# A change to a kernel

A Trainium2 kernel in raw Bass. Each change is traced through the code before it is run; then its result is given, and at the end why.

## The inputs

From the reference program:

~~~python
D_MODEL = 1024
BATCH = 1
SEQ = 256
DEPTH = 2
GRID_W = 64
CTX_LEN = 256
HEAD_DIM = 64
ROPE_THETA = 10000.0
NORM_EPS = 1e-6
NEG_INF = -1e30
SWA_HEADS = 8
SWA_KV_HEADS = 2
WINDOW = 128
BLOCK = 128
RWKV_HEADS = 8
RWKV_WIDTH = RWKV_HEADS * HEAD_DIM
DECAY_LORA = 64
AAA_LORA = 64
GATE_LORA = 128
RWKV_GN_EPS = 64e-5
DIFF_HEADS = 4
DIFF_V_DIM = 2 * HEAD_DIM
DIFF_SUBLN_EPS = 1e-5
N_BRANCHES = 3
D_FF = 2816
N_EXPERTS = 8
TOP_K = 2
D_FF_EXPERT = 3584
MOE_BLOCK = 128
N_DENSE = (DEPTH + 1) // 2
N_MOE = DEPTH // 2
SWA_Q = SWA_HEADS * HEAD_DIM
SWA_KV = SWA_KV_HEADS * HEAD_DIM
RWKV_SPLITS = (RWKV_WIDTH, RWKV_WIDTH, RWKV_WIDTH, DECAY_LORA, DECAY_LORA, AAA_LORA, AAA_LORA, GATE_LORA)
RWKV_COLS = 3 * RWKV_WIDTH + 2 * DECAY_LORA + 2 * AAA_LORA + GATE_LORA
DIFF_QK = DIFF_HEADS * 2 * HEAD_DIM
DIFF_V = DIFF_HEADS * DIFF_V_DIM
IN_SPLITS = (SWA_Q, SWA_KV, SWA_KV, RWKV_COLS, DIFF_QK, DIFF_QK, DIFF_V, N_BRANCHES * D_MODEL)
~~~

The reference program's inputs, by name, type and shape:

~~~text
x: float32 [1, 256, 1024]
c: float32 [1, 1024]
ctx: float32 [1, 256, 1024]
c_ctx: float32 [1024]
ada_w: float32 [2, 1024, 6144]
ada_b: float32 [2, 6144]
pre_mix_g: float32 [2, 1024]
post_mix_g: float32 [2, 1024]
pre_ffn_g: float32 [2, 1024]
post_ffn_g: float32 [2, 1024]
w_in: float32 [2, 1024, 7296]
swa_sink: float32 [2, 8]
rwkv_mu_prev: float32 [2, 1920]
rwkv_mu_next: float32 [2, 1920]
rwkv_w0: float32 [2, 2, 512]
rwkv_w_up: float32 [2, 2, 64, 512]
rwkv_a0: float32 [2, 2, 512]
rwkv_a_up: float32 [2, 2, 64, 512]
rwkv_g_up: float32 [2, 128, 512]
rwkv_k_k: float32 [2, 512]
rwkv_k_a: float32 [2, 512]
rwkv_r_k: float32 [2, 8, 64]
rwkv_lnx_g: float32 [2, 512]
rwkv_lnx_b: float32 [2, 512]
diff_lambda: float32 [2, 4, 64]
diff_subln_g: float32 [2, 128]
proj_swa: float32 [2, 512, 1024]
proj_rwkv: float32 [2, 512, 1024]
proj_diff: float32 [2, 512, 1024]
w_out: float32 [2, 1024, 1024]
ffn_w_gate: float32 [1, 1024, 2816]
ffn_w_up: float32 [1, 1024, 2816]
ffn_w_down: float32 [1, 2816, 1024]
router_w: float32 [1, 1024, 8]
moe_w_gate: float32 [1, 8, 1024, 3584]
moe_w_up: float32 [1, 8, 1024, 3584]
moe_w_down: float32 [1, 8, 3584, 1024]
~~~

## The kernel

This version passes the check below. Parts that the changes do not touch are left out, as marked.

~~~python
import math
from contextlib import ExitStack
import numpy as np
import concourse.bass as bass
from concourse import mybir
D = 1024
T = 512
SEQ = 256
KT = D // 128
HD = 64
CH = 64
NCH = T // CH
# ... lines 13 to 16 left out
NE = 8
# ... lines 18 to 23 left out
BWD = [3, 2, 1, 0, 7, 6, 5, 4]
# ... lines 25 to 50 left out
    eye = np.eye(128, dtype=f)
# ... lines 52 to 56 left out
    two = lambda g: np.stack([g(0), g(1)], 1).astype(f)
    masks = [two(lambda d: later[d](c, r))]
# ... lines 59 to 65 left out
    masks = np.concatenate([np.stack(masks, 1).reshape(128, -1), stacked], 1).astype(f)
# ... lines 67 to 80 left out
M_STRICT_T, M_LEVEL, M_PAIR_T = 0, 1, 7
class Ring:
    def __init__(self, banks, full, free):
        self.banks, self.full, self.free = banks, full, free
        self.made = self.taken = self.due = 0
        self.jobs = {}
# ... lines 87 to 90 left out
        self.taken = self.starts[name]
# ... lines 92 to 94 left out
    def done(self, name=None):
        self.made += 1
        self.jobs[name] = self.made
    def take(self):
        self.taken += 1
        return self.banks[(self.taken - 1) % len(self.banks)]
# ... lines 101 to 122 left out
        self.done, self.copied = sem(name + "_half_products"), sem(name + "_halves_copied")
# ... lines 124 to 126 left out
        self.weights, self.banks = {}, {}
# ... lines 128 to 135 left out
def trunk(nc, io, out):
# ... lines 137 to 142 left out
    with ctx:
# ... lines 144 to 148 left out
        AT = sb("AT", [128, KT, T])
        SLOTS, SLOT = 3, 4096
        WR = sb("WR", [128, SLOTS, SLOT])
        YA = sb("YA", [128, 4, T])
        YB = sb("YB", [128, 4, T])
        YC = sb("YC", [128, 4, T])
# ... lines 155 to 163 left out
        RS = sb("RS", [128, 2, T])
# ... lines 165 to 181 left out
        eye, swap, blk, ones = tb("eye"), tb("swap"), tb("blk"), tb("ones")
        masks = tb("masks").rearrange("p (m d c) -> p m d c", m=8, d=2)
        stacked = tb("stacked").rearrange("p (d c) -> p d c", d=2)
        def area(at, n, w=T):
            return ar[:, at:at + n * w].rearrange("p (n w) -> p n w", n=n)
        Rr, Rk, Rv, Rkk = area(0, 4), area(2048, 4), area(4096, 4), area(6144, 4)
# ... lines 188 to 193 left out
        Sst, bonus_tmp = tail[0], tail[7]
# ... lines 195 to 198 left out
        MV = HTf[:, 0:3072].rearrange("p (b n w) -> p b n w", b=2, n=3)
        LTs = [HTf[:, 3072 + 512 * b:3584 + 512 * b] for b in range(2)]
# ... lines 201 to 238 left out
        CAP, NB = 96, 3
        WIDE = (512, 384)
# ... lines 241 to 274 left out
        banks = [ctx.enter_context(nc.psum_tensor(f"bank{i}", [128, 512], f32))[:, :] for i in range(8)]
        A = Ring(banks[0:3], sem("a_full"), sem("a_free"))
        V_ = Ring(banks[3:6], sem("v_full"), sem("v_free"))
        S = Ring(banks[6:8], sem("s_full"), sem("s_free"))
# ... lines 279 to 374 left out
        def chunk(*parts, to=chunks):
            at, res = 0, []
# ... lines 377 to 382 left out
        for l in range(2):
# ... lines 384 to 421 left out
            else:
                for e in range(NE):
# ... lines 424 to 428 left out
                    for s_ in range(2):
                        n = WIDE[s_]
                        rows = io["moe_w_down"][0, e, 4 * WIDE[0] * s_:4 * WIDE[0] * s_ + 4 * n, :]
                        for c in range(n // 128):
                            chunk(rows.rearrange("(c g p) n -> p c g n", g=4, p=128)[:, c, :, :], to=expert_chunks)
# ... lines 434 to 439 left out
        last = [WR[:, (len(chunks) - i) % SLOTS, :] for i in (3, 2, 1)]
        roomy = [last[0], last[1], last[2], ar[:, 0:SLOT], ar[:, SLOT:2 * SLOT],
                 AT[:, :, :].rearrange("p k t -> p (k t)")]
        W1 = Stream(expert_chunks, [sem(f"expert_weights_in_{i}") for i in range(len(roomy))], roomy)
        W2 = Stream(expert_chunks * 2, [sem(f"overflow_weights_in_{i}") for i in range(len(roomy))], roomy)
        landed, arrive, release = W.landed, W.arrive, W.release
        def lent_tiles(l):
# ... lines 447 to 454 stand in the diff
        def pair(x, q, h):
            return x[64 * h:64 * h + 64, 64 * q:64 * q + 64]
        def items(l):
            qbs = range(2 if l else 0, 4)
            return ([("s", u, qb) for u in range(4) for qb in qbs] + [("d", h, qb) for h in range(4) for qb in qbs])
# ... lines 460 to 469 left out
        def _(pe):
            seen = Seen()
            pe.wait_ge(vectors_in, 16)
            def mm(o, lhsT, rhs, first, last):
                return pe.matmul(o, lhsT, rhs, start=first, stop=last)
            def ada_product(l, j, ring=S):
                first = l == 0 and j < 4
# ... lines 477 to 573 left out
            def halved(h, p, first=None, beside=None):
                x, y, z = [b[:, 0:H] for b in h.banks[p]]
                first_sum = 0 if h.tokens_first else 4 * p
                def product(out, lhs, rhs, opened=False):
                    for k in range(h.K):
                        one, two = lhs[:, k, :], rhs(k)
                        if h.tokens_first:
                            one, two = two[:, 128 * p:128 * p + 128], one
# ... lines 582 to 586 left out
                if first:
                    pe.wait_ge(*first)
# ... lines 589 to 594 left out
                pe.wait_ge(h.copied, h.copies * p + 1)
# ... lines 596 to 603 left out
                pe.wait_ge(h.copied, h.copies * p + 2)
                product(x, h.weight_sum(p, 2), lambda k: h.token_sum(2, k), True)
                pe.wait_ge(h.copied, h.copies * p + 3)
# ... lines 607 to 688 left out
            def narrow(bank, lhs, rhs, opened=False, more=False, crossed=False):
                for q, h in hq:
                    last = pe.matmul(pair(bank, q, 1 - h if crossed else h), lhs(q, h), rhs(q, h),
                                     start=not (opened or (more and q)), stop=not more, skip_group_check=opened or more)
                return last
            def compact(x):
                return lambda q, h: pair(x, q, h)
            def swapped(x):
# ... lines 697 to 704 stand in the diff
                    for h in range(2):
                        bank.append(V_.claim())
                        pe.wait_ge(V_.free, V_.due)
                        V_.done(("against", l, i, n + h))
                    for q in (n, n + 1):
                        for h in range(2):
                            rows = slice(64 * h, 64 * h + 64)
                            last = mm(bank[h][:, 192 * (q - n):192 * (q - n) + 192].rearrange("p (n w) -> p n w", n=3),
# ... lines 713 to 727 stand in the diff
                def level(i, n, beside=None):
                    if n:
# ... lines 730 to 769 stand in the diff
                def y_bank(i):
                    bank = V_.claim()
                    pe.wait_ge(V_.free, V_.due)
# ... lines 773 to 786 stand in the diff
                                    pe.matmul(pair(bank, q, h), pair(Sst, q, h), pair(MV[:, i % 2, 1, :], q, h),
# ... lines 788 to 806 stand in the diff
                        if bank is None:
                            bank = y_bank(i)
                        narrow(bank, lambda q, h: UV[:, q, h, :], lambda q, h: PB[:, q, h, 64:128],
                               opened=i > 0).then_inc(V_.full, 1)
                def state(i):
                    bank = V_.claim()
                    pe.wait_ge(V_.free, V_.due)
                    narrow(bank, lambda q, h: PB[:, q, h, 128:192], lambda q, h: UV[:, q, h, :]).then_inc(V_.full, 1)
                    V_.done(("state", l, i))
                def bonus(i):
                    bank = V_.claim()
                    pe.wait_ge(V_.free, V_.due)
                    pe.wait_ge(bonus_ready, seen(bonus_ready))
                    mm(bank, blk, bonus_tmp, True, True).then_inc(V_.full, 1)
                    V_.done(("bonus", l, i))
# ... lines 822 to 828 stand in the diff
                        S.done(("gram", l, i, what))
                pe.wait_ge(*landed())
                w = arrive().rearrange("p (k n) -> p k n", k=KT)
                for j in range(4):
                    bank = V_.claim()
                    pe.wait_ge(V_.free, V_.due)
                    for k in range(KT):
# ... lines 836 to 839 left out
                        if k == 4 and j >= 2:
                            inverse_doubled(0, j - 2)
                        last = mm(bank, w[:, k, 128 * j:128 * j + 128], AT[:, k, :], k == 0, k == KT - 1)
                    last.then_inc(V_.full, 1)
                    V_.done(("v", l, j))
                    if j:
                        level(0, j - 1)
# ... lines 847 to 883 stand in the diff
            def group_statistic(l, what, j):
                c0 = C0s[l]
                pe.wait_ge(to_pe_v, seen(to_pe_v))
                ring = V_ if what == "mean" else A
                bank = ring.claim()
                pe.wait_ge(ring.free, ring.due)
                src = YA[:, j, c0:T] if what == "mean" else tmpO[j % 2][:, c0:T]
                last = mm(bank[:, c0:T], blk, src, True, True)
                last.then_inc(ring.full, 1)
                ring.done(("gn" + what, l, j))
# ... lines 894 to 899 left out
            def attention_inputs(l):
# ... lines 901 to 904 left out
                feature_major(w8(arrive(), 512), 4, c0, A, ("qs", l), beside=lambda i: beside_queries(l, i))
# ... lines 906 to 925 left out
                for n in range(2):
                    pe.wait_ge(*landed())
                    if l == 0 or n == 1:
# ... lines 929 to 932 left out
                        at = landed()
# ... lines 934 to 956 left out
                at = landed()
                pe.wait_ge(*at)
# ... lines 959 to 989 left out
            def attention(l):
# ... lines 991 to 993 left out
                def beside(i):
# ... lines 995 to 1045 left out
                def values(n):
# ... lines 1047 to 1087 left out
            def merge(l):
# ... lines 1089 to 1095 left out
                if l == 0:
                    for p in range(4):
                        GATE.banks[p] = (A.banks[p % 2], A.banks[2], A.banks[2])
                        if p % 2 == 0:
                            at = landed()
                            pe.wait_ge(*at)
# ... lines 1102 to 1135 left out
                if l == 0:
# ... lines 1137 to 1139 left out
                    for p in range(4):
                        if p % 2 == 0:
                            at = landed()
                            pe.wait_ge(*at)
# ... lines 1144 to 1205 left out
            def ffn(l):
# ... lines 1207 to 1239 left out
                for p in range(4):
                    DOWN.weights[p] = []
                    for f in range(2):
                        at = landed()
# ... lines 1244 to 1267 left out
            def moe(l):
                ranked()
                two = []
                for k in range(KT):
                    if k % 4 == 0:
                        two = [A.claim()]
# ... lines 1274 to 1303 left out
            def experts(p, A, V_, S, W, used):
                def gather(e):
                    pe.wait_ge(to_pe_v, seen(to_pe_v))
                    for n in range(2):
                        bank = S.claim()
                        pe.wait_ge(S.free, S.due)
                        for t in ((0, 1), (2,))[n]:
                            at = 256 * (t % 2)
                            for b in range(2):
                                rows = Atok[:, b, :].rearrange("p (k g i) -> p g k i", g=4, i=32)
# ... lines 1314 to 1328 left out
                def combine(e, piece):
                    ring = (A, V_)[e % 2]
                    pe.wait_ge(ring.free, ring.jobs[("y", p, e, 1)])
                    two = []
# ... lines 1333 to 1336 left out
                    for d in range(2):
                        c = 128 * (2 * piece + d)
                        for y in range(2):
                            for h in range(2):
                                rows = slice(64 * h, 64 * h + 64)
# ... lines 1342 to 1345 left out
                def beside(e, name, s_, c):
# ... lines 1347 to 1377 left out
                def down(e, ring):
# ... lines 1379 to 1383 left out
                    for c in range(7):
# ... lines 1385 to 1387 left out
                        if c in (0, 4):
                            pe.wait_ge(turned_in, 2 * NB * (first + e) + NB * s_ + NB)
# ... lines 1390 to 1411 left out
                first = NE * max(0, p - 1)
                tokens_in, turned_in = gathered_in[p > 0], hidden_in[p > 0]
                gather(0)
                for e in range(NE):
                    gate, up = (A, V_) if e % 2 == 0 else (V_, A)
                    pe.wait_ge(tokens_in, first + e + 1)
# ... lines 1418 to 1432 left out
        def _(act):
# ... lines 1434 to 1437 left out
            def a(ins, s, wait=False):
                own[s.name] = own.get(s.name, 0) + 1
                ins.then_inc(s, 1)
                if wait:
                    act.wait_ge(s, own[s.name])
            def f(out, in_, func, **k):
                return act.activation(out, in_, func, **k)
            def free(ins, name=None):
                ins.then_inc(A.free, 1)
                if name is not None:
                    marks[name] = A.taken
# ... lines 1449 to 1457 left out
            def shifts(c0, m, tiles=range(KT)):
                for k in tiles:
                    for s in range(c0 // SEQ, 2):
                        act.wait_ge(at_scaled, seen(at_scaled))
                        ins = f(AT[:, k, SEQ * s:SEQ * s + SEQ], AT[:, k, SEQ * s:SEQ * s + SEQ], ACT.Identity,
                                bias=mods[:, m + k, s:s + 1])
                    a(ins, at_ready)
            def ada():
# ... lines 1466 to 1468 left out
                act.wait_ge(S.free, S.jobs[("sums", "first")])
# ... lines 1470 to 1473 left out
            def halves_copied(h, p, part, between=None):
# ... lines 1475 to 1477 left out
                for n, bank, at in ((1, x, 0), (3, x, 1), (4, z, 2)):
                    act.wait_ge(h.done, 7 * p + n)
                    f(part[:, H * at:H * at + H], bank, ACT.Copy).then_inc(h.copied, 1)
                    if between:
                        between(n)
            def halves_out(h, MO, SQ, part):
                for p in range(4):
# ... lines 1485 to 1491 left out
                    f(MO[:, 2 * p + 1, 0:H], x, ACT.Copy).then_inc(h.copied, 1)
# ... lines 1493 to 1523 left out
            def decays(l, i, d):
# ... lines 1525 to 1527 left out
                inc = slice(1, CW) if d == 0 else slice(0, CH)
                exc = slice(0, CH) if d == 0 else slice(1, CW)
# ... lines 1530 to 1533 left out
                c = i if d == 0 else BWD[i]
                for j in range(4):
                    f(key_rate[:, d, j, :], Ra[:, d, j, CH * c:CH * c + CH], ACT.Identity, scale=V(l, "k_a", j),
                      bias=cv1[:, j:j + 1])
                f(eS[:, i % 4, 0, qs], Rc[:, d, :, c, 32], ACT.Exp, scale=-KAPPA)
                a(f(eS[:, i % 4, 1, qs], CC[:, qs, CH if d == 0 else 0], ACT.Exp, scale=-KAPPA), decayed)
            def recurrence(l):
                PB, UV, X, XT, T1, G = lent_tiles(l)
                def copied(x, bank):
# ... lines 1543 to 1570 stand in the diff
                act.wait_ge(A.full, A.taken)
                if j:
                    act.wait_ge(to_act, seen(to_act))
                free(f(RS[:, 0, c0:T], bank[:, c0:T], ACT.Sqrt, bias=cvec[:, 1:2]), ("gnroot", l, j))
            def attention_inputs(l):
                c0 = C0s[l]
                for n, (dst, c) in enumerate([(Qs[:, j, :], c0) for j in range(4)] + [(Ks[:, 0, :], 0)] +
                                             [(Qd[:, j, :], c0) for j in range(4)] +
                                             [(Kd[:, j, :], 0) for j in range(4)]):
                    if n >= (5, 9)[l]:
# ... lines 1581 to 1583 left out
                        else:
                            act.wait_ge(qk.done, 7 * p + 7)
                            f(dst[:, 0:H], qk.banks[p][0][:, 0:H], ACT.Copy).then_inc(qk.copied, 1)
                    else:
                        bank = A.take()
                        act.wait_ge(A.full, A.taken)
                        free(f(dst[:, c:T], bank[:, c:T], ACT.Copy))
# ... lines 1591 to 1600 left out
                for p in range(2):
                    halves_copied(val, p, value_part)
                    act.wait_ge(val.done, 7 * p + 7)
                    f(Vt[:, p, 384:640], val.banks[p][0][:, 0:H], ACT.Copy).then_inc(val.copied, 1)
                act.wait_ge(lam_in, seen(lam_in))
                a(f(cvec[:, 4:6], cvec[:, 4:6], ACT.Exp), lam_out)
            def attention(l):
                its = items(l)
                c0 = C0s[l]
                for n in range(len(its) + 1):
# ... lines 1611 to 1624 left out
                    if n >= 1:
# ... lines 1626 to 1629 left out
                        for c in range(2 if kind == "s" else 1):
                            bank = PT.take()
                            act.wait_ge(PT.full, PT.taken)
                            f(PTb[:, c, 0:nk], bank[:, 0:nk], ACT.Copy).then_inc(PT.free, 1)
# ... lines 1634 to 1687 left out
            def ffn(l):
# ... lines 1689 to 1692 left out
                for j in range(1, FT // 2):
                    c = j - 1
                    for g in range(2):
# ... lines 1696 to 1698 left out
                        for n, (bank, at) in enumerate(((x, 0), (z, 2), (x, 1))):
                            act.wait_ge(half_done[g], 7 * c + n + 1)
                            f(part[g][:, H * at:H * at + H], bank, ACT.Copy).then_inc(half_copied[g], 1)
# ... lines 1702 to 1737 left out
            def experts(p, A, V_, S):
# ... lines 1739 to 1741 left out
                for e in range(NE):
# ... lines 1743 to 1752 left out
                    for y in range(2):
                        bank = full(gate, ("y", p, e, y))
                        f(Ysb[:, y, :], bank[:, :], ACT.Copy).then_inc(gate.free, 1)
# ... lines 1756 to 1764 left out
        def _(dve):
# ... lines 1766 to 1768 left out
            def v(ins, s=None, wait=True):
                s = s or chain[0]
                own[s.name] = own.get(s.name, 0) + 1
                ins.then_inc(s, 1)
                if wait:
                    dve.wait_ge(s, own[s.name])
            def vf(ins, wait=True):
                ins.then_inc(V_.free, 1)
                if wait:
                    dve.wait_ge(V_.free, V_.taken)
            TT, TS, STT = dve.tensor_tensor, dve.tensor_scalar, dve.scalar_tensor_tensor
# ... lines 1780 to 1790 left out
            def ada_turned(l, j, ring=S):
                bank = ring.take()
                dve.wait_ge(ring.full, ring.taken)
                TT(mods[:, 4 * j:4 * j + 4, :], columns_turned(l, j, bank),
                   V(l, "ada_b")[:, 4 * j:4 * j + 4].unsqueeze(2).to_broadcast([128, 4, 2]), ALU.add).then_inc(ring.free, 1)
# ... lines 1796 to 1818 left out
            def diagonal(i, r, c0):
# ... lines 1820 to 1823 left out
                v(TT(diag[i].rearrange("p (b t) -> p b t", b=4)[:, b, :], eye.unsqueeze(1).to_broadcast([128, n, 128]),
                     r[:, b].unsqueeze(2).to_broadcast([128, n, 128]), ALU.mult), diag_ready, wait=False)
# ... lines 1826 to 1829 left out
            def first_pair(j):
                job = A.jobs[("ada", 0, j)]
                dve.wait_ge(A.full, job)
                two = slice(2 * j, 2 * j + 2)
                turned = columns_turned(0, j, A.banks[(job - 1) % 3])
                TT(mods[:, 0:16, :].rearrange("p (m k) s -> p m k s", m=2)[:, :, two, :],
                   turned.rearrange("p (m k) s -> p m k s", m=2),
                   V(0, "ada_b")[:, 0:16].rearrange("p (m k) -> p m k", m=2)[:, :, two].unsqueeze(3)
                   .to_broadcast([128, 2, 2, 2]), ALU.add).then_inc(A.free, 1)
# ... lines 1839 to 1894 left out
            def logit_weights():
# ... lines 1896 to 1903 left out
                v(TT(logit_cols[:, 3:19], logit_cols[:, 3:19], eye[:, 104:120], ALU.add), wait=False)
                v(dve.tensor_copy(swr[:, 2, :, 8:16], rwt), swr_ready)
            def shift_columns():
                bank = V_.take()
                dve.wait_ge(V_.full, V_.taken)
                v(dve.tensor_copy(shift_rows, bank[:, 1:2].to_broadcast([128, 128])), shift_rows_ready, wait=False)
# ... lines 1910 to 1980 left out
            def select(e):
                for b in range(2):
                    r = rt[:, b, :]
                    ins = TS(Psel[:, e % 2, b, :], tb("iota")[:, 0:CAP], r[:, 56 + e:57 + e], r[:, 16 + e:17 + e],
                             ALU.is_equal, ALU.mult)
                    v(ins, chain[0] if b == 0 else to_pe_v, wait=False)
# ... lines 1987 to 1995 left out
            def output_weights(h, p):
                for at in h.weights[p]:
                    dve.wait_ge(*at[0:2])
# ... lines 1999 to 2005 left out
            def halves_added(h, p, out11, out22, out12, part, middle=None):
                x, y, z = [b[:, 0:H] for b in h.banks[p]]
                p1, p12, p2 = [part[:, H * i:H * i + H] for i in range(3)]
                dve.wait_ge(h.copied, h.copies * p + 1)
# ... lines 2010 to 2013 left out
                dve.wait_ge(h.copied, h.copies * p + 3)
# ... lines 2015 to 2018 left out
            def halves_joined(h, p, which, old, MO, part):
# ... lines 2020 to 2025 left out
                dve.wait_ge(h.copied, 4 * p + 4)
                v(TT(HM[which][:, f2, a], old[:, f2, a], MO[:, f2, a], ALU.mult), hm_ready, wait=False)
            def shifted(l, n):
# ... lines 2029 to 2033 left out
                x2 = x.rearrange("p (s t) -> p s t", s=2)
                b2 = bank[:, :].rearrange("p (s t) -> p s t", s=2)
                v(STT(x2[:, :, 1:SEQ], b2[:, :, 0:SEQ - 1], V(l, "mu_p", n), x2[:, :, 1:SEQ], ALU.mult, ALU.add))
                ins = STT(x2[:, :, 0:SEQ - 1], b2[:, :, 1:SEQ], V(l, "mu_n", n), x2[:, :, 0:SEQ - 1], ALU.mult,
# ... lines 2038 to 2044 left out
            def recurrence_inputs(l):
# ... lines 2046 to 2056 left out
                def scans(n):
# ... lines 2058 to 2060 left out
                    for c in range(NCH):
# ... lines 2062 to 2066 left out
                        ins = dve.tensor_tensor_scan(o, onesw, i_, 0.0, ALU.mult, ALU.add)
                        v(ins, dve_step if c < NCH - 1 else scanned, wait=False)
# ... lines 2069 to 2090 left out
            def bonus_keys(l, j):
                t = bonus_tmp
                v(TT(t, Ra[:, 0, j, :], Ra[:, 1, j, :], ALU.add))
                v(TS(t, t, V(l, "k_a", j), cv2[:, j:j + 1], ALU.mult, ALU.add), wait=False)
# ... lines 2095 to 2099 left out
            def bonus_out(j):
                bank = V_.take()
                dve.wait_ge(V_.full, V_.taken)
                STT(YC[:, j, :], bank[:, :], 64.0, Rv[:, j, :], ALU.mult, ALU.mult).then_inc(V_.free, 1)
# ... lines 2104 to 2110 left out
            def by_direction(x, i, width, first=0, count=CH):
                p, d, j = x.ap[0], x.ap[1], x.ap[2]
                at = x.offset + width * i + first
                return bass.AP(x.tensor, at, [list(p), [d[0] + width * (BWD[i] - i), 2], [j[0], 4], [1, count]])
            def centre(l, i):
                rows = Rc.rearrange("p d j c w -> p d j (c w)")
                middle = by_direction(rows, i, CW, 32, 1)
                v(TT(CC.rearrange("p (d j) w -> p d j w", d=2), by_direction(rows, i, CW, 0, CW),
                     middle.to_broadcast([128, 2, 4, CW]), ALU.subtract), centred, wait=False)
# ... lines 2120 to 2123 left out
            def rates_in(l, i):
                dve.wait_ge(decayed, seen(decayed, 2))
                b = i % 2
                v(TT(per_d(BK[b][:, :, 0:64]), both(Rkk, i), by_direction(Ra, i, CH), ALU.mult), wait=False)
                v(TT(per_d(BK[b][:, :, 64:128]), both(Rk, i), key_rate, ALU.mult))
            def operands(l, i):
                b = i % 2
                for d in range(2):
                    qs = slice(4 * d, 4 * d + 4)
                    v(STT(per_q(MV[:, b, 0, :])[:, qs, :], Rkk[:, :, tokens(i, d)], -1.0, per_q(E2)[:, qs, :], ALU.mult,
                          ALU.mult), wait=False)
                scaled = BK[b].rearrange("p q (n w) -> p q n w", n=2)
                v(TT(scaled, scaled, per_q(E3).unsqueeze(2).to_broadcast([128, 8, 2, 64]), ALU.mult), operands_ready,
                  wait=False)
            def responses(l, i):
                v(TT(per_d(per_q(MV[:, i % 2, 1, :])), both(Rr, i), per_d(per_q(E1)), ALU.mult), responses_ready,
                  wait=False)
            def recurrence(l):
                PB, UV, X, XT, T1, G = lent_tiles(l)
                eyes = MV[:, 0, 2, :]
                def dq(x):
                    return x.rearrange("p (d q w) -> p d q w", d=2, q=4)
                def mk(m):
                    return masks[:, m, :, :].unsqueeze(2).to_broadcast([128, 2, 4, CH])
                def step_product(bank):
# ... lines 2149 to 2156 stand in the diff
                    LT = LTs[i % 2]
                    dve.copy_predicated(dq(LT), mk(M_STRICT_T).bitcast(u32), step_product(bank)).then_inc(S.free, 1)
                    dve.wait_ge(S.free, S.taken)
                    v(TT(dq(XT[0]), dq(LT), mk(M_PAIR_T), ALU.mult), inverse_ready, wait=False)
                def kept(i, n0, n1):
                    for n in range(n0, n1):
                        bank = V_.take()
                        dve.wait_ge(V_.full, V_.taken)
                        q, h = n // 2 * 2, n % 2
                        TT(PB[:, q:q + 2, h, :], bank[:, 0:384].rearrange("p (q w) -> p q w", q=2),
                           stacked[:, q // 4, :].unsqueeze(1).to_broadcast([128, 2, 192]), ALU.mult).then_inc(V_.free, 1)
                def emitted(i):
                    bank = V_.take()
                    dve.wait_ge(V_.full, V_.taken)
                    for d in range(2):
                        c = tokens(i, d)
                        ins = TT(YA[:, :, c], bank[:, 256 * d:256 * d + 256].rearrange("p (q w) -> p q w", q=4),
                                 YA[:, :, c], ALU.add)
                    ins.then_inc(V_.free, 1)
                def state(i):
# ... lines 2177 to 2181 left out
                    if i == 0:
                        v(TT(per_q(Sst), per_q(bank[:, :]), scale, ALU.mult), state_ready)
                        dve.sem_inc(V_.free, 1)
                    else:
                        TT(Sst, bank[:, :], Sst, ALU.add).then_inc(V_.free, 1)
                        dve.wait_ge(V_.free, V_.taken)
                        v(TT(per_q(Sst), per_q(Sst), scale, ALU.mult), state_ready, wait=False)
                centre(l, 0)
                for b in range(2):
                    for h in range(2):
                        rows = slice(64 * h, 64 * h + 64)
                        v(dve.tensor_copy(per_q(MV[rows, b, 2, :]), eye[rows, rows].unsqueeze(1).to_broadcast([64, 8, CH])),
# ... lines 2194 to 2196 left out
                for x in (X[0], LTs[0], LTs[1]):
                    v(dve.tensor_copy(x, eyes), wait=False)
                shifted(l, 8)
                responses(l, 0)
                S.begin(("steps", l))
                dve.wait_ge(dve_step, own[dve_step.name])
# ... lines 2203 to 2246 stand in the diff
                        bonus_in(l, i)
                emitted(NCH - 1)
            def recurrence_output(l):
                c0 = C0s[l]
                dve.wait_ge(V_.free, V_.taken)
# ... lines 2252 to 2259 left out
                for j in range(4):
                    bank = V_.take()
# ... lines 2262 to 2275 left out
            def attention_inputs(l):
# ... lines 2277 to 2281 left out
                def rope(n):
                    x, half = rope_tiles[n][:, SEQ:T], rtmp[:, 0, 0:SEQ]
                    if n < (5, 9)[l]:
                        kind, at = (("qs", 0), ("ks", 4), ("qd", 5))[(n >= 4) + (n >= 5)]
                        dve.wait_ge(A.free, A.jobs[((kind, l), n - at)])
# ... lines 2287 to 2332 left out
            def attention(l):
                its = items(l)
                c0 = C0s[l]
                def maxima(n):
# ... lines 2337 to 2339 left out
                    for c in range(2):
# ... lines 2341 to 2347 left out
                        v(dve.tensor_reduce(st[:, n % 4, c, 0:1], bank[:, 0:nk], AX.X, ALU.max), wait=c > 0)
# ... lines 2349 to 2410 left out
            def merge(l):
# ... lines 2412 to 2416 left out
                def diff_scaled(j):
                    dve.wait_ge(AE.free, marks[("dfroot", l, j)])
                    v(dve.reciprocal(RS[:, 1, c0:T], RS[:, 0, c0:T]), to_act)
                    ins = STT(YC[:, j, c0:T], YC[:, j, c0:T], cvec[:, 7:8], RS[:, 1, c0:T], ALU.mult, ALU.mult)
# ... lines 2421 to 2559 left out
            def experts(p, A, V_, S):
# ... lines 2561 to 2563 left out
                def weigh(e):
                    for b in range(2):
                        r = rt[:, b, :]
                        for y, (n, c0, c1) in enumerate(((2, 0, 64), (4, 64, 96))):
                            ins = TS(Pw[:, b, 128 * y:128 * y + 128].rearrange("p (n c) -> p n c", n=n),
# ... lines 2569 to 2571 left out
                def gathered(e):
                    x = XE[:, e % 2, :, :, :]
                    for n in range(2):
                        bank = full(S, ("gather", p, e, n))
                        for t in ((0, 1), (2,))[n]:
                            ins = dve.transpose(x[:, t, :, :].rearrange("p k s -> p (k s)"), bank[:, 256 * (t % 2):256 * (t % 2) + 256])
# ... lines 2578 to 2719 left out
def kernel(**inputs):
# ... lines 2721 to 2724 left out
    io = {n: nc.dram_tensor("in_" + n, a.shape, mybir.dt.float32, kind="ExternalInput").ap() for n, a in arrays.items()}
# ... lines 2726 to 2729 left out
~~~

## The check

Each version is built for the chip and then run in the instruction-level simulator with its race detector on. The run must end, and the outputs must be finite and agree with the reference within bounds. A version can fail by a data race, a semaphore race, a deadlock, NaN or inf, wrong values, a read of memory that it has not written, or a refusal by the build. The simulator fills memory that was never written with NaN and refuses most reads of bytes that still belong to an earlier tile. The race detector takes semaphore waits and drains, with what follows from them, as order. Queue order serves between TensorE's matmuls and transposes, except in the row-tile case below; on another engine it does not order a compute instruction's write after an earlier compute instruction's read, whatever the distance. It also counts as data races, when nothing orders them, two engines on one PSUM bank and 32-partition quadrant, reads included; two matmuls from different row tiles of one tiling mode into one bank and quadrant; and two Pool instructions in which different Q7 cores both read or both write the same 16 partitions, the cores being counted from each operand's start partition. A wait on an engine's compute instruction covers its earlier compute instructions. Most reads of SBUF or PSUM bytes last written under another tensor's name are refused, padding included.

## Change 1, to the kernel above

~~~diff
--- before.py
+++ after.py
@@ -447,8 +447,15 @@
             x, x2 = [WR[:, i, :] for i in lent[l]]
             return (x[:, 0:3072].rearrange("p (q h w) -> p q h w", q=8, h=2),
                     x[:, 3072:4096].rearrange("p (q h w) -> p q h w", q=8, h=2),
-                    [x2[:, 512 * n:512 * n + 512] for n in (1, 0)], [x2[:, 512 * n:512 * n + 512] for n in (3, 2)],
+                    [x2[:, 512 * n:512 * n + 512] for n in (1, 0)], [x2[:, 512 * n:512 * n + 512] for n in (3, 2, 6)],
                     x2[:, 2048:2560], x2[:, 2560:3072])
+        def level_banks(i, n):
+            return [banks[(0, 1, 6)[(5 * i + n + m) % 3]] for m in range(2)]
+        def grown_bank(i, n):
+            return banks[(0, 1, 6)[(5 * i + n + 2) % 3]]
+        def turned_bank(i, n):
+            return banks[(0, 1, 6)[(5 * i + n) % 3]]
+        solved_bank, gram_bank = banks[2], banks[7]
         C0s = (0, SEQ)
         LAM = [0.8 - 0.6 * math.exp(-0.3 * l) for l in range(2)]
         hq = [(q, h) for q in range(8) for h in range(2)]
@@ -697,8 +704,6 @@
                 return lambda q, h: pair(x, q, 1 - h)
             def recurrence(l):
                 PB, UV, X, XT, T1, G = lent_tiles(l)
-                grown, grown_turned, level_bank, gram_bank = banks[0], banks[1], banks[6], banks[7]
-                two = (banks[2], banks[7])
                 def against(i, n):
                     b = i % 2
                     bank = []
@@ -713,15 +718,18 @@
                                       BK[b][rows, q, :], MV[rows, b, :, 64 * q:64 * q + 64], True, True)
                             if q == n + 1:
                                 last.then_inc(V_.full, 1)
-                def values_turned(i):
-                    for h in range(2):
+                def value_turned(i, q, h):
+                    c = CH * (i if q < 4 else BWD[i])
+                    last = mm(pair(gram_bank, q, h), Rv[64 * h:64 * h + 64, q % 4, c:c + CH],
+                              eye[64 * h:64 * h + 64, 64 * h:64 * h + 64], True, True)
+                    if q == 7:
+                        last.then_inc(A.full, 1)
                         A.done(("vt", l, i, h))
-                    for q, h in hq:
-                        c = CH * (i if q < 4 else BWD[i])
-                        last = mm(two[h][64:128, 64 * q:64 * q + 64], Rv[64 * h:64 * h + 64, q % 4, c:c + CH],
-                                  eye[64 * h:64 * h + 64, 64 * h:64 * h + 64], True, True)
-                        if q == 7:
-                            last.then_inc(A.full, 1)
+                def solve(i, q, h):
+                    last = mm(pair(solved_bank, q, 1 - h), pair(XT[2], q, 1 - h), pair(G, q, 1 - h), True, True)
+                    if q == 7:
+                        last.then_inc(A.full, 1)
+                        A.done(("U", l, i, h))
                 def gram(i, what, bank, q, h):
                     ba, aa = BK[i % 2][64 * h:64 * h + 64, q, 0:64], pair(MV[:, i % 2, 0, :], q, h)
                     return mm(pair(bank, q, h), *((aa, ba) if what == "X" else (ba, aa)), True, True)
@@ -730,40 +738,51 @@
                         pe.wait_ge(A.free, A.jobs[("X", l, i, n - 1)])
                     else:
                         pe.wait_ge(inverse_ready, seen(inverse_ready))
-                    S.done(("T1", l, i, n))
+                        if i:
+                            pe.wait_ge(A.free, A.jobs[("G", l, i - 1)])
+                    if beside == "solve":
+                        pe.wait_ge(A.free, A.jobs[("XT", l, i - 1, 4)])
                     if beside == "X":
                         pe.wait_ge(operands_ready, seen(operands_ready))
                         pe.wait_ge(A.free, A.jobs[("vt", l, i, 1)])
                     if beside == "LT":
                         pe.wait_ge(S.free, S.jobs[("gram", l, i + 1, "X")])
                     for q in range(8):
+                        bank = level_banks(i, n)[q // 4]
                         for h in range(2):
-                            ins = mm(pair(level_bank, q, 1 - h if n else h), pair(LTs[i % 2], q, h),
-                                     pair(X[n > 0], q, h), True, True)
-                            if (q, h) == (7, 1):
-                                ins.then_inc(S.full, 1)
-                        if beside:
-                            for h in range(2):
+                            ins = mm(pair(bank, q, 1 - h if n else h), pair(LTs[i % 2], q, h), pair(X[n > 0], q, h), True, True)
+                        if q % 4 == 3:
+                            ins.then_inc(S.full, 1)
+                            S.done(("T1", l, i, n, q // 4))
+                        for h in range(2 if beside else 0):
+                            if beside == "solve":
+                                solve(i - 1, q, h)
+                            elif beside == "values":
+                                value_turned(i, q, h)
+                            else:
                                 last = gram(i + 1, beside, gram_bank, q, h)
-                    if beside:
+                    if beside in ("X", "LT"):
                         last.then_inc(S.full, 1)
                         S.done(("gram", l, i + 1, beside))
                 def inverse_doubled(i, n):
-                    pe.wait_ge(S.free, S.jobs[("T1", l, i, n)])
+                    x, t1 = (swapped(XT[1]), swapped(T1)) if n else (compact(XT[0]), compact(T1))
                     if n:
                         pe.wait_ge(A.free, A.jobs[("XT", l, i, n - 1)])
-                    x, t1 = (swapped(XT[1]), swapped(T1)) if n else (compact(XT[0]), compact(T1))
+                    elif i:
+                        pe.wait_ge(A.free, A.jobs[("XT", l, i - 1, 4)])
                     if n < 4:
                         A.done(("X", l, i, n))
                     A.done(("XT", l, i, n))
                     for q in range(8):
+                        if q % 4 == 0:
+                            pe.wait_ge(S.free, S.jobs[("T1", l, i, n, q // 4)])
                         if n < 4:
                             for h in range(2):
-                                ins = mm(pair(grown, q, h), x(q, h), t1(q, h), True, True)
+                                ins = mm(pair(grown_bank(i, n), q, h), x(q, h), t1(q, h), True, True)
                                 if (q, h) == (7, 1):
                                     ins.then_inc(A.full, 1)
                         for h in range(2):
-                            last = mm(pair(grown_turned, q, 1 - h), t1(q, h), x(q, h), True, True)
+                            last = mm(pair(turned_bank(i, n), q, 1 - h), t1(q, h), x(q, h), True, True)
                     last.then_inc(A.full, 1)
                 def emits(i):
                     return not (l == 1 and i < 4)
@@ -773,14 +792,16 @@
                     V_.done(("y", l, i))
                     return bank
                 def from_state(i):
+                    right = grown_bank(i, 4)
                     bank = None
+                    if i and emits(i):
+                        bank = y_bank(i)
+                    pe.wait_ge(A.free, A.jobs[("XT", l, i, 3)])
                     if i:
-                        if emits(i):
-                            bank = y_bank(i)
                         pe.wait_ge(state_ready, seen(state_ready))
                         for q in range(8):
                             for h in range(2):
-                                pe.matmul(pair(grown, q, 1 - h), pair(MV[:, i % 2, 0, :], q, h), pair(Sst, q, h),
+                                pe.matmul(pair(right, q, 1 - h), pair(MV[:, i % 2, 0, :], q, h), pair(Sst, q, h),
                                           start=q == 0, stop=False, skip_group_check=True)
                             if bank is not None:
                                 for h in range(2):
@@ -788,19 +809,11 @@
                                               start=q == 0, stop=False, skip_group_check=True)
                     pe.wait_ge(V_.free, V_.jobs[("against", l, i, 7)])
                     pe.wait_ge(A.free, A.jobs[("vt", l, i, 1)])
-                    last = narrow(grown, lambda q, h: PB[:, q, h, 0:64], lambda q, h: UV[:, q, h, :], opened=i > 0,
+                    last = narrow(right, lambda q, h: PB[:, q, h, 0:64], lambda q, h: UV[:, q, h, :], opened=i > 0,
                                   crossed=True)
                     last.then_inc(A.full, 1)
                     A.done(("G", l, i))
                     return bank
-                def solve(i):
-                    pe.wait_ge(A.free, A.jobs[("XT", l, i, 4)])
-                    for h in range(2):
-                        A.done(("U", l, i, h))
-                    for q, h in hq:
-                        last = mm(two[h][0:64, 64 * q:64 * q + 64], pair(XT[1], q, 1 - h), pair(G, q, 1 - h), True, True)
-                        if q == 7:
-                            last.then_inc(A.full, 1)
                 def y_of_chunk(i, bank):
                     pe.wait_ge(A.free, A.jobs[("U", l, i, 1)])
                     if emits(i):
@@ -822,7 +835,7 @@
                 def gram_alone(i):
                     pe.wait_ge(operands_ready, seen(operands_ready))
                     pe.wait_ge(S.free, S.made)
-                    for what, bank in (("X", gram_bank), ("LT", level_bank)):
+                    for what, bank in (("X", gram_bank), ("LT", banks[6])):
                         for q, h in hq:
                             last = gram(i, what, bank, q, h)
                         last.then_inc(S.full, 1)
@@ -847,37 +860,39 @@
                 pe.wait_ge(responses_ready, seen(responses_ready))
                 against(0, 0)
                 pe.wait_ge(V_.free, V_.jobs[("v", l, 3)])
-                values_turned(0)
+                for q, h in hq:
+                    value_turned(0, q, h)
                 inverse_doubled(0, 2)
                 against(0, 2)
                 ybank = None
                 for i in range(NCH):
                     if i:
                         level(i, 0)
-                        solve(i - 1)
                         inverse_doubled(i, 0)
+                        level(i, 1, "solve")
+                        inverse_doubled(i, 1)
                         y_of_chunk(i - 1, ybank)
-                        level(i, 1)
                         state(i - 1)
-                        inverse_doubled(i, 1)
-                        values_turned(i)
+                        level(i, 2, "values")
                         if i <= 4:
                             bonus(i - 1)
-                        level(i, 2)
+                        inverse_doubled(i, 2)
                         pe.wait_ge(responses_ready, seen(responses_ready))
                         against(i, 0)
-                        inverse_doubled(i, 2)
-                        against(i, 2)
                     level(i, 3, "X" if i < NCH - 1 else None)
-                    against(i, 4)
+                    against(i, 2 if i else 4)
                     inverse_doubled(i, 3)
-                    against(i, 6)
+                    against(i, 4 if i else 6)
                     level(i, 4, "LT" if i < NCH - 1 else None)
-                    if i == 0:
+                    if i:
+                        against(i, 6)
+                    else:
                         pe.wait_ge(uv_cleared, seen(uv_cleared))
                     ybank = from_state(i)
                     inverse_doubled(i, 4)
-                solve(NCH - 1)
+                pe.wait_ge(A.free, A.jobs[("XT", l, NCH - 1, 4)])
+                for q, h in hq:
+                    solve(NCH - 1, q, h)
                 y_of_chunk(NCH - 1, ybank)
                 release(V_)
                 release(V_)
@@ -1543,28 +1558,29 @@
                     A.take()
                     act.wait_ge(A.full, A.taken)
                     free(f(x, bank, ACT.Copy))
-                def stacked_in(rows):
+                def stacked_in(rows, bank, first):
+                    A.take()
+                    A.take()
+                    act.wait_ge(A.full, A.taken)
                     for h in range(2):
-                        A.take()
-                        act.wait_ge(A.full, A.taken)
-                        bank = (banks[2], banks[7])[h]
-                        free(f(UV[rows, :, h, :], bank[rows, :].rearrange("p (q w) -> p q w", q=8), ACT.Copy))
+                        at = 64 * (h ^ first)
+                        free(f(UV[rows, :, h, :], bank[at:at + 64, :].rearrange("p (q w) -> p q w", q=8), ACT.Copy))
                 for d in range(2):
                     decays(l, 1, d)
                 for i in range(NCH):
-                    if i:
-                        stacked_in(slice(0, 64))
                     for n in range(5):
+                        if n == 1 and i:
+                            stacked_in(slice(0, 64), solved_bank, 1)
                         if n == 2:
-                            stacked_in(slice(64, 128))
+                            stacked_in(slice(64, 128), gram_bank, 0)
                         if n < 4:
-                            copied(X[1], banks[0])
+                            copied(X[1], grown_bank(i, n))
                         else:
-                            copied(G, banks[0])
-                        copied(XT[1], banks[1])
+                            copied(G, grown_bank(i, n))
+                        copied(XT[1 + n // 4], turned_bank(i, n))
                         if n in (2, 3) and i + 2 < NCH:
                             decays(l, i + 2, n - 2)
-                stacked_in(slice(0, 64))
+                stacked_in(slice(0, 64), solved_bank, 1)
             def group_root(l, j):
                 c0 = C0s[l]
                 bank = A.take()
@@ -2149,8 +2165,11 @@
                     S.take()
                     dve.wait_ge(S.full, S.taken)
                     return dq(bank)
-                def masked(n):
-                    TT(dq(T1), step_product(banks[6]), mk(M_LEVEL + 1 + n), ALU.mult).then_inc(S.free, 1)
+                def masked(i, n):
+                    for d in range(2):
+                        bank = level_banks(i, n)[d]
+                        TT(dq(T1)[:, d], step_product(bank)[:, d],
+                           masks[:, M_LEVEL + 1 + n, d, :].unsqueeze(1).to_broadcast([128, 4, CH]), ALU.mult).then_inc(S.free, 1)
                 def begin_inverse(i, bank=banks[7]):
                     dve.copy_predicated(dq(X[0]), mk(M_LEVEL).bitcast(u32), step_product(bank)).then_inc(S.free, 1)
                 def begin_turned(i, bank=banks[7]):
@@ -2203,44 +2222,56 @@
                 begin_inverse(0)
                 begin_turned(0, banks[6])
                 centre(l, 1)
-                masked(0)
+                masked(0, 0)
                 shifted(l, 9)
                 rates_in(l, 1)
                 operands(l, 1)
                 shifted(l, 10)
-                masked(1)
+                masked(0, 1)
                 responses(l, 1)
                 shifted(l, 11)
                 for i in range(NCH):
                     if i:
-                        masked(0)
+                        masked(i, 0)
                         if i < NCH - 1:
                             dve.wait_ge(A.full, A.jobs[("G", l, i - 1)])
                             rates_in(l, i + 1)
                             operands(l, i + 1)
-                        masked(1)
+                        masked(i, 1)
+                        if i < NCH - 1:
+                            responses(l, i + 1)
+                        if i + 2 < NCH:
+                            centre(l, i + 2)
+                        masked(i, 2)
                         if not (l == 1 and i - 1 < 4):
                             emitted(i - 1)
-                        if i < NCH - 1:
-                            responses(l, i + 1)
                         state(i - 1)
                         if i <= 4:
                             bonus_out(i - 1)
-                    masked(2)
-                    if i == 0:
+                    else:
+                        masked(i, 2)
                         v(dve.memset(UV[0:64, :, :, :], 0.0), uv_cleared, wait=False)
                     kept(i, 0, 2)
-                    if i + 2 < NCH:
-                        centre(l, i + 2)
-                    if i < 4:
-                        bonus_keys(l, i)
-                    kept(i, 2, 4)
-                    masked(3)
-                    kept(i, 4, 6)
+                    if i == 0:
+                        centre(l, 2)
+                        bonus_keys(l, 0)
+                        kept(i, 2, 4)
+                    masked(i, 3)
+                    if i:
+                        kept(i, 2, 4)
+                    else:
+                        kept(i, 4, 6)
                     if i < NCH - 1:
                         begin_inverse(i + 1)
-                    kept(i, 6, 8)
-                    masked(4)
+                    if i:
+                        kept(i, 4, 6)
+                        if i < 4:
+                            bonus_keys(l, i)
+                    else:
+                        kept(i, 6, 8)
+                    masked(i, 4)
+                    if i:
+                        kept(i, 6, 8)
                     if i < NCH - 1:
                         begin_turned(i + 1)
                     if i < 4:
~~~

### Trace

1. Hunks in order.
 - Tiles: `XT` gains a third tile at index 6, columns 3072:3584 of the lent slot. New helpers rotate banks 0, 1, 6; `solved_bank` is bank 2, `gram_bank` bank 7.
 - PE: `value_turned` fills bank 7 and `solve` bank 2, both per (q, h).
 - PE `level`: two banks, two S jobs, a new G wait and new companions.
 - PE `inverse_doubled`: S waits per half, rotated outputs.
 - PE `from_state`: bank `right`, new XT wait. `gram_alone`: bank 6 named directly. Chunk loop reordered.
 - ACT: `stacked_in` takes two jobs, then copies; `XT[1 + n // 4]`.
 - DVE: `masked(i, n)` in two halves; chunk loop reordered.

2. Tile space. `x2` is a 4096-column slot. X takes 0:1024, XT[0] and XT[1] 1024:2048, T1 2048:2560, G 2560:3072, XT[2] 3072:3584. There is no overlap among these, and ACT writes XT[2] at n=4 before `solve` reads it.

3. Bank rotation. Put r = (5i+n)%3. `level` writes indices r and r+1, grown is r+2, turned is r. For i=0: n=0 gives level banks 0, 1, grown 6, turned 0; n=1 gives level 1, 6, grown 0, turned 1; n=2 gives level 6, 0, grown 1, turned 6.
 Could `level(0,1)` overwrite something live? Bank 1 held the second T1 half, whose S.free was awaited at q=4 of `inverse_doubled(0,0)`. Bank 6 held grown, and `pe.wait_ge(A.free, A.jobs[("X", l, i, n - 1)])` covers ACT's read. ACT may still be reading turned in bank 0, which this level does not touch.
 `inverse_doubled(0,1)` then writes grown into bank 0, after the wait on XT(0,0). Its turned goes to bank 1 after T1 half 0 is free. The cycle holds for each n.

4. Chunk border, i=1: 5i=5, r=2, so level banks are 6 and 0, grown 1, turned 6. The preceding step (0,4) had r=1: level 1, 6, right bank 0, turned 1. Bank 6 was released by T1(0,4,1). Bank 0 holds G, covered by the added `A.jobs[("G", l, i - 1)]`. Bank 1 holds XT(0,4), covered by the new `elif i` wait. At (7,0), r=35%3=2, the same pattern.
 `right` at (0,4) is bank 0, which is turned(0,3). `pe.wait_ge(A.free, A.jobs[("XT", l, i, 3)])` precedes both writers into it.

5. First use. Does `level(0,0)` hit banks 0 and 1 while an older A job is read? It waits on `inverse_ready`, made after `begin_turned`, behind operands that needed ACT's `decayed`. ACT's position relative to its last A copy is in left-out lines; the printed lines show no unordered read. Bank 6's gram LT is read before `inverse_ready` too, so `level(0,1)` is ordered.

6. Bank 7. Writers are gram X(i+1), gram LT(i+1), then value_turned(i+1). X waits for vt(i,1). LT waits for the X job's S.free. value_turned(i+1) follows `level(i+1,0)`, whose `inverse_ready` comes after DVE waited `S.free, S.taken` for LT. All three handovers are closed. For bank 2, solve(i) is issued after `y_of_chunk(i-1)` waited for U(i-1,1).

7. Row tiles. `value_turned` goes from rows 64h to partitions 64h; `solve` from rows 64(1-h) to partitions 64(1-h). `level`, grown and turned each give the two row tiles opposite halves. Different quadrants, so no conflict inside a bank; reuse between steps follows a reader's wait.

8. Counts on A. PE at i≥1: X0, XT0, U0, U1, X1, XT1, vt0, vt1, X2, XT2, X3, XT3, G, XT4. ACT: n=0 pair; U pair before n=1; vt pair before n=2; then pairs, with G and XT4 last. They match; at i=0 no U pair, the rest equal. The final solve is matched by the final `stacked_in`. For U, h=0 lies at partitions 64:128 and `h ^ 1` reads at=64; for vt, h=0 is read at 0. Values go to the right UV slots. ScalarE may read PSUM and write SBUF in fp32, and every start is 0 or 64.

9. Counts on S. Each level makes halves 0 and 1 at q=3 and q=7, then, beside "X" or "LT", the gram inc. `masked` takes two, each with one S.free inc; `begin_inverse` or `begin_turned` takes the next. T1 half d holds q 4d..4d+3, and `inverse_doubled` awaits half q//4 at q=0 and 4. The mask slice [128,64] broadcast to [128,4,64] matches the half product. T1 overwrite at n+1 waits on S.full, issued after the earlier products; the Trainium skill states matmuls complete in program order.

10. Operand reuse. Can XT[1] at (i,0) destroy the solve's operand? `solve(i-1)` reads XT[2], rewritten only at (i,4). G is likewise rewritten at (i,4). `level(i,1,"solve")` awaits XT(i-1,4); G was awaited at `level(i,0)`. UV rows 64:128 are rewritten after vt(i), which PE issues after `y_of_chunk(i-1)` and `state(i-1)`. UV rows 0:64 get U(i-1) after from_state(i-1).

11. DVE reorder. For i≥1, `centre(i+2)` now stands before `masked(i,2)`. Could ACT's decays(i+2) overwrite E1 while `responses(i+1)` reads it? `responses` stands before `centre`, and ACT needs `centred`, which covers DVE's earlier instructions. CC was read by decays(i+1), and `rates_in(i+1)` awaited `decayed`. `eS[(i+2)%4]` differs from slots i-1 and i, though state's scale line is left out. `bonus_keys(i)` follows `bonus_out(i-1)`, so PE has finished reading bonus_tmp.

12. Deadlock, chunk i≥1. PE: y, state, level 2, bonus, inverse 2, against 0, level 3, against 2, inverse 3, against 4, level 4, against 6, from_state, inverse 4. DVE: masked 2, emitted, state, bonus_out, kept 0-2, masked 3, kept 2-4, begin_inverse, kept 4-6, masked 4, kept 6-8, begin_turned.
 V_ has three banks. With bonus, in layer 0, against 0 needs y and state freed, both behind masked 2, whose level is already issued. against 2 needs bonus and the first kept. against 4 needs jobs freed in kept 0-2 and 2-4, the latter behind masked 3 whose level precedes it. against 6 needs kept 2-4 and 4-6, before masked 4. `level(4,"LT")` needs begin_inverse, reached without it. No cycle. Without bonus (i>4) the due jobs shift one place: against 0 needs an older kept and y, against 2 needs state and the first kept; also free. At i=0 the PE and DVE orders agree the same way.

13. After the loop. Final U waits order ACT's reads of banks 0, 1, 6, 2, and T1(7,4,1) was awaited, so later A and S claims start clean.

14. Weighing. The riskiest new access is `level` writing bank r+1, the former G or grown bank; it is closed by the added G wait and the X wait. The remaining doubt lies in left-out lines before `level(0,0)`. The forecast is a pass.

Verdict before the run: it passes the check (chance of passing: 83 in 100).

### Result

The version passed the check.

## Why change 1 passed

A near version failed with a data race:

~~~text
RaceCondition: Single-core race (core 0)
WRITE(WR) without proper synchronization with prior op READ(WR) which is PE instruction #814, but this WRITE is only synchronized with PE instructions through #813.
Prior Instruction I-1005 :  PE Matmult wait:S[v_free]>=23 out=[dt.float32@bank4_set:[[512, 64], [1, 64]]] in=[dt.float32@WR_set+11264:[[12288, 128], [1, 64]], dt.float32@WR_set+8320:[[12288, 128], [1, 64]]] start_tensor_calc=True stop_tensor_calc=True tile_size=(128, 64) tile_position=(0, 0) 
[cut]
~~~

From that version to this one:

~~~diff
--- before.py
+++ after.py
@@ -873,6 +873,6 @@
                         inverse_doubled(i, 1)
                         y_of_chunk(i - 1, ybank)
+                        state(i - 1)
                         level(i, 2, "values")
-                        state(i - 1)
                         if i <= 4:
                             bonus(i - 1)
~~~

The easiest break is the value half of `UV`. ACT rewrites it for chunk i in `stacked_in(slice(64, 128), gram_bank, 0)`, while `state(i - 1)` still needs the old chunk, because its matmuls take `UV[:, q, h, :]` over all 128 partitions. ACT's only barrier there is `act.wait_ge(A.full, A.taken)`, met by `value_turned`. That wait covers the PE instructions up to the last value matmul.

In this version `state(i - 1)` stands before `level(i, 2, "values")`, so the wait covers it. The kernel before had the same order: `state(i - 1)`, then `values_turned(i)`.

The near version swapped the two calls. The prior read in its message, PE #814, takes WR+8320 and WR+11264. With rows of 3 × 4096 elements these are slot 2 columns 128 and 3072, that is `PB[:, 0, 0, 128:192]` and `UV[:, 0, 0, :]`: the first matmul of `state`. The write is synchronized only through #813, which fits the last value matmul that closes `level`. The writer is cut off the message; it is likely ACT's copy into `UV`.

The deciding rule comes from the check's statement: a wait on an engine's compute instruction covers its earlier compute instructions, not its later ones.

On a chip. No chip run of this version is shown, and a pass in the simulator leaves that open.

The trace in hindsight. The forecast was right. Step 10 decided it: it named the rewrite of `UV` rows 64:128 and the order that protects it, `state(i-1)` issued before the values of chunk i. The near run shows that this order is needed. Steps 5 and 11 rested partly on left-out lines, ACT's position before the first level and the scale line of `state`. The pass settles both for the simulator, along with the V_ ring order of step 12. Step 14 named the level's second bank as riskiest; the near run shows a race at `UV` instead.

To carry over. When a product is moved to run beside another one, find the buffer that its evacuating copy overwrites, and check that every earlier reader of that buffer is a PE matmul issued before the matmul whose increment releases the copy, or is otherwise ordered before the copy.
